# A change to a kernel

A Trainium2 kernel in raw Bass. Each change is traced through the code before it is run; then its result is given, and at the end why.

## The inputs

From the reference program:

~~~python
D_MODEL = 1024
BATCH = 1
SEQ = 512
DEPTH = 1
LRU_WIDTH = 512
LRU_BLOCKS = 8
LRU_BD = LRU_WIDTH // LRU_BLOCKS
LRU_C = 8.0
CONV_W = 4
DIFF_HEADS = 4
DIFF_HD = 64
DIFF_QBLK = 128
SWA_HEADS = 8
SWA_KV_HEADS = 2
SWA_GROUP = SWA_HEADS // SWA_KV_HEADS
SWA_HD = 64
WINDOW = 128
SWA_BLK = WINDOW
N_BRANCHES = 3
BRANCH_WIDTH = 512
REL_BUCKETS = 32
REL_MAX_DIST = 128
N_ATTN_HEADS = DIFF_HEADS + SWA_HEADS
N_EXPERTS = 32
TOP_K = 4
D_FF = 1024
SWIGLU_LIMIT = 7.0
SWIGLU_ALPHA = 1.702
MOE_BLK = 128
NORM_EPS = 1e-6
NEG_INF = -1e30
IN_SPLITS = (LRU_WIDTH, LRU_WIDTH,
             DIFF_HEADS * 2 * DIFF_HD, DIFF_HEADS * 2 * DIFF_HD, DIFF_HEADS * 2 * DIFF_HD,
             SWA_HEADS * SWA_HD, SWA_KV_HEADS * SWA_HD, SWA_KV_HEADS * SWA_HD,
             N_BRANCHES * D_MODEL)
IN_WIDTH = sum(IN_SPLITS)
DN_HEADS = 8
DN_HEAD_DIM = 64
DN_WIDTH = DN_HEADS * DN_HEAD_DIM
DN_CONV = 3
DN_CHUNK = 64
ATT_GROUPS = ((128, 1), (512, 4), (2048, 16))
N_GROUPS = 3
def setup_inputs(seed=0):
    out = dict(first_inputs(seed))
    for name, value in second_inputs(seed + 1).items():
        if name != "x":
            out[name + "_2"] = value
    return out
def setup_inputs(seed=0):
    import zlib
    import numpy as np
    out = dict(_drawn_inputs(seed))
    spreads = {}
    factors = {'norm_mix': 5.698,
     'norm_ffn': 2.866,
     'conv_b': 3.281,
     'lru_ba': 8.0,
     'lru_bx': 8.0,
     'diff_qnorm': 8.0,
     'diff_knorm': 8.0,
     'diff_lambda': 4.247,
     'diff_subln': 38.121,
     'swa_qnorm': 8.0,
     'swa_knorm': 8.0,
     'swa_sinks': 200.0,
     'b_router': 14.574,
     'b1': 8.0,
     'b2': 42.304,
     'dn_out_norm_w_2': 21.092,
     'attn_q_norm_w_2': 23.759,
     'attn_k_norm_w_2': 22.407,
     'norm2_w_2': 6.488}
    for name, (base, spread) in spreads.items():
        noise = np.random.default_rng([zlib.crc32(name.encode()), seed]).standard_normal(out[name].shape)
        drawn = base * np.exp(spread * noise) if base else spread * noise
        out[name] = jnp.asarray(drawn.astype(out[name].dtype))
    for name, factor in factors.items():
        out[name] = (out[name] * factor).astype(out[name].dtype)
    return out
~~~

## The kernel

This version passes the check below. Parts that the changes do not touch are left out, as marked.

~~~python
from contextlib import ExitStack, contextmanager
import math
import numpy as np
import concourse.bass as bass
from concourse import mybir
F32 = mybir.dt.float32
U32 = mybir.dt.uint32
I32 = mybir.dt.int32
F32R = mybir.dt.float32r
ACT = mybir.ActivationFunctionType
ALU = mybir.AluOpType
AX = mybir.AxisListType
P = 128
T = 512
TT = T // P
D = 1024
DK = D // P
# ... lines 18 to 22 left out
E = 32
TOPK = 4
DFF = 1024
# ... lines 26 to 118 left out
    for name, (_, n) in COLS.items():
# ... lines 120 to 129 left out
    at = -(-nc.sbuf_base // 32) * 32
    full = stack.enter_context(nc.sbuf_tensor(name, shape, F32))
    return full, nc.alloc_sbuf_tensor_at(name + "_part", shape, F32R, offset=at)
def product(nc, out, x, y, start, stop, gives=None):
    first = nc.tensor.matmul(out, x[0], y[0], start=start, stop=False)
# ... lines 135 to 138 left out
class WeightRing:
    def __init__(self, nc, ctx):
        self.nc = nc
        self.buf, self.part = twin(nc, ctx, "weight_ring", [P, 12, UNIT_F])
        self.loaded = [ctx.enter_context(nc.semaphore(f"weights_loaded{s}")) for s in range(8)]
# ... lines 144 to 176 left out
        for _ in range(n):
# ... lines 178 to 222 left out
def build(nc, a, out):
    ctx = ExitStack()
    with ctx:
        dma_ok = ctx.enter_context(nc.allow_non_contiguous_dma(reason="weight tiles are strided"))
        ring = WeightRing(nc, ctx)
        def sb(stack, name, shape, dt=F32):
            return stack.enter_context(nc.sbuf_tensor(name, shape, dt))
        x_tok, x_part = twin(nc, ctx, "x_tok", [P, TT, D])
        xn_tok, xn_part = twin(nc, ctx, "xn_tok", [P, TT, D])
        cols = sb(ctx, "cols", [P, NCOLS])
        const_w = sum(n for _, n in CONST_W)
        const = sb(ctx, "const", [P, const_w])
        small = sb(ctx, "small", [P, 64])
        ps = ctx.enter_context(nc.psum_tensor("ps", [P, 8, 512], F32))
        K = {}
        at = 0
# ... lines 239 to 241 left out
        ident, head_sum, ones = K["ident"], K["head_sum"], K["ones"]
# ... lines 243 to 246 left out
        def stage(*names):
            with ExitStack() as s:
                sems = [s.enter_context(nc.semaphore(n)) for n in names]
                with nc.Block() as block:
                    yield [block] + sems
                nums = [x.num for x in sems]
                nc.all_engine_barrier(sems_to_clear=range(min(nums), max(nums) + 1))
# ... lines 254 to 258 left out
        ring.slots = 4
# ... lines 260 to 267 left out
        ring.add_pair(wide(w_in, 2560), DK, 512, by_rows=False)
# ... lines 269 to 310 left out
        gate_rows = sb(first_block, "gate_rows", [P, 2, D])
        def reset_ring():
            nums = [s.num for s in ring.loaded + [ring.used, ring.rounded, ring.split]]
            nc.all_engine_barrier(sems_to_clear=range(min(nums), max(nums) + 1))
# ... lines 315 to 327 left out
            def _(sp):
                sp.dma_start(c_raw, a["columns"][:, 0:DK]).then_inc(c_loaded, 16)
                for c in range(DK):
                    sp.dma_start(ring.buf[:, 4 + c, :], w_ada[P * c:P * c + P, 0:2048]).then_inc(tile_loaded[c], 16)
                    if c == 1:
                        sp.dma_start(cols[:, :], a["columns"]).then_inc(small_loaded, 16)
                for t in range(TT):
                    sp.dma_start(x_tok[:, t, :], a["x"][0, P * t:P * t + P, :]).then_inc(x_loaded[t], 16)
                sp.wait_ge(c_loaded, 16)
                sp.wait_ge(cond_ready, 1)
                ring.load(sp, 2)
# ... lines 339 to 357 left out
            def _(pe):
                pe.wait_ge(const_loaded, 16)
                for b in range(16):
                    pe.wait_ge(mod_summed, b // 8 + 1)
                    last = nc.tensor.matmul(ps[:, 0, b:b + 1], mod_sum[:, P * b:P * b + P], ones[:, 0:1], start=True, stop=True)
                last.then_inc(picked, 1)
# ... lines 364 to 410 left out
        NORM = ["norm_summed", "norm_rooted", "norm_rows", "norm_turned", "norm_full", "norm_odd", "norm_hi", "norm_lo"]
# ... lines 412 to 464 left out
        xn_flat = xn_tok[:, :, :].rearrange("p t d -> p (t d)")
        def chan(buf, at_, n=BC, w=T):
# ... lines 467 to 927 left out
        def stream(hT, elements, batches, units, order, sq, factors, v_turn, stats, s_buf, p_turned, sub=None, merge=None, side=None, lse_of=None, mods=None):
# ... lines 929 to 950 left out
            with stage("group_ready", "bank_free0", "bank_free1", "squared", "summed", "rooted", "factors_ready", "spread_ready",
# ... lines 952 to 1155 left out
                def _(act):
# ... lines 1157 to 1269 left out
                    def round_weights():
                        act.wait_ge(weights_ready, 1)
                        nc.scalar.activation(lse_of["parts"][0:8], lse_of["turned"], ACT.Copy).then_inc(shares_rounded, 1)
# ... lines 1273 to 1312 left out
                def _(dve):
# ... lines 1314 to 1444 left out
                    def split_weights():
                        dve.wait_ge(shares_rounded, 1)
                        nc.vector.tensor_tensor(lse_of["parts"][32:40], lse_of["turned"], lse_of["parts"][0:8], ALU.subtract).then_inc(shares_split, 1)
# ... lines 1448 to 1503 left out
        def merge_elements(elements, sources, gates_first=()):
            unit = max([e["unit"] for e in elements], default=-1) + 1
            first = []
# ... lines 1507 to 1578 left out
        order = lay_out(elements, batches, units, subs=[4 * h + 3 for h in range(4)], room_after=("weigh", 15), out_after=("evict", 15),
                        gate_after=("scale", 2, 1), mods=8, after=[[("evict", 15)], [("sub_mul", 3), ("score", 23)], [("read", 23)]])
# ... lines 1581 to 1596 left out
                def _(sp):
                    ring.load(sp, 6 * NB)
# ... lines 1599 to 1667 left out
                def _(sp):
                    if load_x is not None:
                        sp.dma_start(x_tok[:, :, :], load_x.rearrange("(t p) d -> p t d", p=P)).then_inc(x_loaded, 16)
                    for dst, src in more:
                        sp.dma_start(dst, src).then_inc(more_loaded, 16)
                    ring.load(sp, 4)
                    if more:
                        sp.wait_ge(more_loaded, 16 * len(more))
# ... lines 1676 to 1694 left out
                def _(act):
                    for k in range(DK):
                        nc.scalar.activation(hi[:, k, :], full[:, k, :], ACT.Copy).then_inc(rounded, 1)
                    for j in range(2):
                        ring.ahead("act", act, first_unit + 2 * j + 2)
                        for t in range(TT):
                            act.wait_ge(x_ready, 4 * j + t + 1)
                            nc.scalar.activation(ring.buf[:, 11 - 4 * j, 512 * t:512 * t + 512], x_tok[:, t, 512 * j:512 * j + 512], ACT.Square,
                                                 accum_out=small[:, 4 * j + t:4 * j + t + 1])
# ... lines 1704 to 1735 left out
        slot_hot = sb(moe, "slot_hot", [P, TOPK * TT, P])
# ... lines 1737 to 1777 stand in the diff
                    sp.wait_ge(h_ready, t + 1)
# ... lines 1779 to 1790 stand in the diff
                    if k >= 4:
# ... lines 1792 to 1795 left out
                def turn_back(t):
                    if t >= 2:
                        pe.wait_ge(h_ready, t - 1)
# ... lines 1799 to 1817 left out
                pe.wait_ge(chosen_ready, 1)
                nc.tensor.matmul(ps[:, 1, 0:E * TT + E], K["before"], chosen[:, :, :].rearrange("p t e -> p (t e)"), start=True, stop=False)
                nc.tensor.matmul(ps[:, 1, 0:E * TT + E], ones, chosen_before[:, :, :].rearrange("p t e -> p (t e)"), start=False, stop=True)\
                    .then_inc(places_ready, 1)
                pe.wait_ge(rows_made, 2 * TOPK)
                for j in range(TOPK * TT):
                    pe.wait_ge(slots_ready, j + 1)
# ... lines 1825 to 1840 stand in the diff
                    act.wait_ge(norm_turned, k + 1)
                    nc.scalar.activation(hfT[:, k, :], ps[:, k % 4, :], ACT.Identity, scale=mod_cols[:, 32 + k:33 + k],
                                         bias=mod_cols[:, 24 + k:25 + k]).then_inc(hf_even, 1)
                    if k in (2, 4):
                        round_first(1 + k // 2)
                act.wait_ge(turned_logits, 1)
                nc.scalar.activation(logits_t[:, :], ps[0:E, 4, :], ACT.Copy).then_inc(logits_copied, 1)
                for t in range(TT):
                    act.wait_ge(h_turned, t + 1)
                    nc.scalar.activation(h_out[:, t, :], h_banks(t), ACT.Copy).then_inc(h_ready, 1)
                act.wait_ge(hot_made, 1)
                for j in range(TOPK):
# ... lines 1853 to 1862 stand in the diff
                nc.vector.scalar_tensor_tensor(mod_cols[:, 32:40], mod_cols[:, 32:40], 1.0, col("norm_ffn", 0, 8), ALU.add, ALU.mult)
# ... lines 1864 to 1919 left out
                for j in range(TOPK * TT):
                    nc.vector.tensor_scalar(slot_hot[:, j, :], K["slot_iota"], slot_of[:, j // TT, j % TT:j % TT + 1], None, ALU.is_equal)\
                        .then_inc(slots_ready, 1)
                nc.vector.tensor_copy(most[:, :], small[:, 12:13])
                for j in range(TOPK):
                    nc.vector.tensor_tensor(placed[:, j], hot[:, j], logits[:, :, :], ALU.mult)
                dve.drain()
# ... lines 1927 to 1934 stand in the diff
                nc.vector.reciprocal(small[:, 4:4 + TT], small[:, 0:TT])
                dve.drain()
                nc.vector.tensor_tensor(soft[:, :, :], soft[:, :, :], small[:, 4:4 + TT].unsqueeze(2).to_broadcast([P, TT, TOPK]), ALU.mult)
                dve.drain()
                for j in range(TOPK):
                    nc.vector.tensor_tensor(placed[:, j], hot[:, j], soft[:, :, j:j + 1].to_broadcast([P, TT, E]), ALU.mult)
# ... lines 1941 to 1963 stand in the diff
            class Turn:
                def __init__(self, r, k, e, s):
                    self.first, self.last = s == 0, s == 12 * E - 4
# ... lines 1967 to 2005 left out
            def meet(eng, count):
                eng.drain()
                eng.nop().then_inc(joined, 1)
                eng.wait_ge(joined, count)
# ... lines 2010 to 2015 left out
# ... lines 2016 to 2022 stand in the diff
                def load_b1(e):
                    row = b1[e:e + 1, :] if isinstance(e, int) else b1[bass.ds(e, 1), :]
                    for r in range(2):
                        sp.dma_start(b1_full[r:P:32, :], row.rearrange("e (n f) -> (e n) f", n=4)).then_inc(b1_loaded, 16)
# ... lines 2027 to 2058 left out
                    each_turn(sp, prologue, turn)
# ... lines 2060 to 2070 stand in the diff
                def one_round(r):
                    if rounds:
                        pool.wait_ge(table_read, r + 1)
# ... lines 2074 to 2094 left out
            def on_tensor(pe):
# ... lines 2096 to 2100 left out
                def up(t):
# ... lines 2102 to 2107 left out
                    for k in range(DK):
                        h = t.half(k)
                        w_hi, w_lo = hi_half(h), lo_half(h)
                        x_hi, x_lo = xg_hi[:, k, :], xg_lo[:, k, :]
                        pe.wait_ge(w_split, h[0] + 1)
                        for n in range(4):
# ... lines 2114 to 2119 stand in the diff
                        pe.wait_ge(b2_added, 4)
                    for m in range(4):
# ... lines 2122 to 2125 left out
                        for k in range(2):
                            x_hi, x_lo = (x[:, 2 * m + k, :] for x in (hid_hi, hid_lo))
                            for n in range(2):
                                f = slice(512 * n, 512 * n + 512)
                                last = product(nc, ps[:, 6 + n, :], (x_hi, x_lo), (w_hi[:, k, f], w_lo[:, k, f]),
# ... lines 2131 to 2141 stand in the diff
                        if j == 0:
                            pe.wait_ge(hot_ready, t.block)
                        last = nc.tensor.matmul(ps[:, 5, 0:2 * E], slot_hot[:, j, :], hot_row[:, j // TT, j % TT].rearrange("p a e -> p (a e)"),
# ... lines 2145 to 2163 stand in the diff
                        turn_inputs(1 - t.parity, t.nth_after)
                    if not t.first:
# ... lines 2166 to 2177 left out
            def on_scalar(act):
# ... lines 2179 to 2191 left out
                def read_out(t):
                    buf = 1 - t.parity
                    act.wait_ge(y_free, t.i)
                    act.wait_ge(used, t.half(3 if t.last else 11)[0] + (1 + free0))
                    nc.scalar.activation(y_out[:, buf, :], ps[:, 6:8, :].rearrange("p b n -> p (b n)"), ACT.Copy).then_inc(y_read, 1)
                def prologue(t):
                    round_b1(t.i)
                    if rounds:
                        for o in range(4):
                            round_half(t, o)
# ... lines 2202 to 2207 stand in the diff
                            act.wait_ge(turned, t.i * 2 + (s - 1))
                            nc.scalar.activation(hid_hi[:, 4 * s:4 * s + 4, :],
                                                 ps[:, 4 + s, :].rearrange("p (c n) -> p c n", c=4), ACT.Copy).then_inc(hid_rounded, 1)
                    if not t.last:
# ... lines 2212 to 2215 left out
                        for s in range(2):
                            act.wait_ge(glu_ready, t.i * 2 + (s + 1))
                            half = slice(512 * s, 512 * s + 512)
                            nc.scalar.activation(glu[:, half], glu[:, half], ACT.Gelu_apprx_sigmoid).then_inc(act_ready, 1)
                        if t.more:
                            round_inputs(t.i + 2)
                        if not t.first:
                            for o in range(12, 16):
                                round_half(t, o)
# ... lines 2225 to 2235 stand in the diff
                    dve.wait_ge(w_rounded, h[0] + 1)
                    nc.vector.tensor_tensor(lo_half(h), full_half(h), hi_half(h), ALU.subtract).then_inc(w_split, 1)
                def split_b1(n):
                    dve.wait_ge(b1_rounded, n + 2)
                    nc.vector.scalar_tensor_tensor(b1_parts[:, :], b1_full[:, :], K["b1_low"], b1_parts[:, :], ALU.mult, ALU.subtract)\
                        .then_inc(b1_ready, 1)
                def split_inputs(n):
                    for s in range(2):
                        dve.wait_ge(xg_rounded, n * 2 + (s - 1))
                        last = nc.vector.tensor_tensor(xg_lo[:, 4 * s:4 * s + 4, :], ps[:, 4 + s, :].rearrange("p (c n) -> p c n", c=4),
                                                       xg_hi[:, 4 * s:4 * s + 4, :], ALU.subtract)
# ... lines 2247 to 2253 stand in the diff
                        nc.vector.tensor_scalar(slot_of[:, :, :], slot_of[:, :, :], -float(P), None, ALU.add)
                        dve.drain()
                        for j in range(TOPK * TT):
                            nc.vector.tensor_scalar(slot_hot[:, j, :], K["slot_iota"], slot_of[:, j // TT, j % TT:j % TT + 1], None, ALU.is_equal)
                        dve.drain().then_inc(hot_ready, 1)
                        dve.wait_ge(table_ready, t.block)
                        dve.wait_ge(y_free, t.i + 2)
# ... lines 2261 to 2268 stand in the diff
                        for o in range(4):
                            split_half(t, o)
                    else:
# ... lines 2272 to 2278 stand in the diff
                            dve.wait_ge(hid_rounded, t.i * 2 + (s - 1))
                            nc.vector.tensor_tensor(hid_lo[:, 4 * s:4 * s + 4, :],
                                                    ps[:, 4 + s, :].rearrange("p (c n) -> p c n", c=4),
                                                    hid_hi[:, 4 * s:4 * s + 4, :], ALU.subtract).then_inc(hid_ready, 1)
# ... lines 2283 to 2288 stand in the diff
                        for s in range(2):
                            pairs = ps[:, 2 * s:2 * s + 2, :].rearrange("p b (n two) -> p b n two", two=2)
                            half = slice(512 * s, 512 * s + 512)
                            nc.vector.tensor_scalar(glu[:, half].rearrange("p (b n) -> p b n", b=2), pairs[:, :, :, 0], LIMIT, None,
                                                    ALU.min).then_inc(glu_ready, 1)
# ... lines 2294 to 2301 stand in the diff
                            half = slice(512 * s, 512 * s + 512)
                            dve.wait_ge(act_ready, t.i * 2 + (s + 1))
                            nc.vector.scalar_tensor_tensor(lin[:, half], lin[:, half], 1.0, glu[:, half], ALU.add, ALU.mult)\
# ... lines 2305 to 2310 left out
                with when_needed(dve):
# ... lines 2312 to 2319 stand in the diff
        pass_sems = ["hot_ready", "table_ready", "table_read", "x_turned", "xg_rounded", "xg_ready", "up_read",
# ... lines 2321 to 2336 stand in the diff
                sp.wait_ge(y_stored[0], 16 * (E // 2 - 1))
                sp.wait_ge(y_stored[1], 16 * (E // 2 - 2))
                sp.dma_start(y_of[0], rows_of(0)).then_inc(first_rows, 16)
                sp.wait_ge(halves_used, 12 * E - 4)
                sp.wait_ge(y_stored[1], 16 * (E // 2 - 1))
                sp.dma_start(y_of[1], rows_of(1)).then_inc(second_rows, 16)
# ... lines 2343 to 2346 left out
                for t in range(TT):
                    sp.dma_start(y_of[3][:, t, :], rows_of(3)[:, t, :]).then_inc(last_rows[t], 16)
                sp.wait_ge(second_added, 1)
                for u, (tile, dims) in enumerate(first_tiles):
                    sp.dma_start(ring.view(ring.buf, u, dims), tile).then_inc(tiles_loaded, 16)
# ... lines 2352 to 2365 stand in the diff
                    act.wait_ge(x_ready, t + 1)
# ... lines 2367 to 2372 stand in the diff
                dve.wait_ge(first_rows, 16)
# ... lines 2374 to 2402 left out
        ring.limit = None
# ... lines 2404 to 2451 left out
            def _(sp):
                for _ in range(2):
                    ring.landed_before(sp)
                sp.dma_start(x_mid.rearrange("(t p) d -> p t d", p=P), x_tok[:, :, :]).then_inc(x_stored, 16)
                sp.dma_start(w_ab, w_in2[:, 2048:2080].rearrange("(k p) n -> p k n", p=P)).then_inc(ab_loaded, 16)
                sp.dma_start(masks[:, :, :], a["joins"].rearrange("p (m i) -> p m i", i=HD)).then_inc(ab_loaded, 16)
                ring.load(sp, 8)
                sp.wait_ge(ab_loaded, 32)
                sp.wait_ge(x_stored, 16)
# ... lines 2461 to 2661 left out
        joined, kbg = room[8:10], room[10:12]
# ... lines 2663 to 2976 left out
            def _(sp):
                ring.load(sp, 2)
            @block.tensor
            def _(pe):
                for n, t in enumerate(tiles_in_order):
                    pe.wait_ge(rows_ready, n + 1)
                    for c in range(BC):
                        last = nc.tensor.transpose(ps[:, 4 + n, P * c:P * c + P], v_tok[:, t, P * c:P * c + P], ident)
                    last.then_inc(turned, 1)
            @block.scalar
            def _(act):
                for pair in tile_pairs:
                    nc.scalar.activation(v_tok[:, pair, :], dn_out[:, pair, :], ACT.Square).then_inc(squared, 1)
                act.wait_ge(sums_ready, 1)
                nc.scalar.activation(roots, sums, ACT.Sqrt, scale=1.0 / HD, bias=col("eps")).then_inc(rooted, 1)
                ring.ahead("act", act, first_unit)
                for n, t in enumerate(tiles_in_order):
                    act.wait_ge(turned, n + 1)
                    act.wait_ge(rows_ready, TT)
                    nc.scalar.activation(dn_out[:, :, P * t:P * t + P], ps[:, 4 + n, :].rearrange("p (c n) -> p c n", c=BC), ACT.Copy)
# ... lines 2997 to 3081 left out
        order = lay_out(elements, batches, units, out_after=("evict", 23), after=[[], [("w_sum",)]], lse=True)
# ... lines 3083 to 3100 left out
            def _(sp):
                ring.load(sp, FFC)
# ... lines 3103 to 3180 left out
            def _(pe):
                for j in range(ND):
                    w = ring.take(pe)
                    pe.wait_ge(hid_split, j + 1)
                    for t in range(TT):
                        for h in range(2):
                            for k in range(2):
                                tok = slice(P * t, P * t + P)
                                last = product(nc, ps[:, 2 * t + h, :], (hid_hi2[:, j % 4, k, tok], actT_lo[:, 2 * j + k, tok]),
                                               cols_of(w, k, 512 * h, 512), j == 0 and k == 0, j == ND - 1 and k == 1)
                        if j == ND - 1:
                            last.then_inc(down_ready, 1)
                    if j < ND - 1:
                        last.then_inc(ring.used, 1)
            @block.scalar
            def _(act):
                for j in range(ND):
                    if j >= 4:
                        act.wait_ge(ring.used, first_down - ring.base + j - 3)
                    nc.scalar.activation(hid_hi2[:, j % 4], actT[:, 2 * j:2 * j + 2, :], ACT.Copy).then_inc(hid_rounded, 1)
                    ring.ahead("act", act, first_down + j + 1)
            @block.vector
            def _(dve):
                for j in range(ND):
                    dve.wait_ge(hid_rounded, j + 1)
                    nc.vector.tensor_tensor(actT_lo[:, 2 * j:2 * j + 2, :], actT[:, 2 * j:2 * j + 2, :], hid_hi2[:, j % 4], ALU.subtract)\
                        .then_inc(hid_split, 1)
                    ring.ahead("dve", dve, first_down + j + 1)
                for t in range(TT):
                    dve.wait_ge(down_ready, t + 1)
                    nc.vector.tensor_tensor(x_tok[:, t, :], x_tok[:, t, :], ps[:, 2 * t:2 * t + 2, :].rearrange("p b n -> p (b n)"),
                                            ALU.add).then_inc(rows_ready, 1)
            @block.sync
            def _(sp):
                ring.load(sp, ND)
                for t in range(TT):
                    sp.wait_ge(rows_ready, t + 1)
                    sp.dma_start(out[0, P * t:P * t + P, :], x_tok[:, t, :]).then_inc(stored, 16)
                sp.wait_ge(stored, 16 * TT)
# ... lines 3220 to 3230 left out
    order = [0, 1, 2, 3] + [4 + 4 * g + j for g in range(2) for j in SWA_ORDER]
# ... lines 3232 to 3253 left out
~~~

## The check

Each version is built for the chip and then run in the instruction-level simulator with its race detector on. The run must end, and the outputs must be finite and agree with the reference within bounds. A version can fail by a data race, a semaphore race, a deadlock, NaN or inf, wrong values, a read of memory that it has not written, or a refusal by the build. The simulator fills memory that was never written with NaN and refuses most reads of bytes that still belong to an earlier tile.

## Change 1, to the kernel above

~~~diff
--- before.py
+++ after.py
@@ -1737,41 +1737,49 @@
         h_rows = nc.dram_tensor("h_rows", (T, D), F32).ap()
         x_rows = sb(moe, "gathered_rows", [P, 2, D])
         y_rows = nc.dram_tensor("y_rows", (TOPK * T, D), F32).ap()
-        router = ctx.enter_context(ExitStack())
-        hfT = sb(router, "hfT", [P, DK, T])
-        logits_t = sb(router, "logits_turned", [E, T])
-        logits = sb(router, "logits", [P, TT, E])
-        w_router = sb(router, "w_router_rows", [P, DK, E])
-        b2_sb = sb(router, "b2_rows", [E, D])
-        chosen = sb(router, "chosen", [P, TT + 1, E])
-        chosen_before = sb(router, "chosen_before", [P, TT + 1, E])
-        weight_te = sb(router, "weight_te", [P, TT, E])
-        hot = sb(router, "hot", [P, TOPK, TT, E])
-        placed = sb(router, "placed", [P, TOPK, TT, E])
-        top = sb(router, "top", [P, TT, 8])
-        top_at = sb(router, "top_at", [P, TT, 8], U32)
-        top_atf = sb(router, "top_atf", [P, TT, 8])
-        pairs_at = sb(router, "pairs_at", [P, TT, 4])
-        weight_et, bias_rows2 = xn_flat[0:E, 0:T], xn_flat[0:E, T:T + D]
+        experts = ctx.enter_context(ExitStack())
+        xg_hi = sb(experts, "gathered_hi", [P, DK, P], F32R)
+        xg_lo = sb(experts, "gathered_lo", [P, DK, P], F32R)
+        b1_pick = sb(experts, "b1_pick", [P, 1], F32R)
+        b1_full = sb(experts, "b1_full", [P, 512])
+        b1_parts = sb(experts, "b1_parts", [P, 512], F32R)
+        glu = sb(experts, "glu", [P, DFF])
+        lin = sb(experts, "lin", [P, DFF])
+        hid_hi = sb(experts, "hidden_hi", [P, DK, P], F32R)
+        hid_lo = sb(experts, "hidden_lo", [P, DK, P], F32R)
+        y_out = sb(experts, "expert_out", [P, 2, D])
+        top_at = sb(experts, "top_at", [P, TT, 8], U32)
+        hfT = ring.buf[:, 4:6, :].rearrange("p s n -> p (s n)").rearrange("p (k t) -> p k t", k=DK)
+        y_flat = y_out[:, :, :].rearrange("p a d -> p (a d)")
+        by_tile = lambda at, n, w: y_flat[:, at:at + n * w].rearrange("p (t e) -> p t e", t=n)
+        by_choice = lambda at: y_flat[:, at:at + TOPK * TT * E].rearrange("p (j t e) -> p j t e", j=TOPK, t=TT)
+        logits, weight_te = by_tile(0, TT, E), by_tile(128, TT, E)
+        chosen, chosen_before = by_tile(256, TT + 1, E), by_tile(416, TT + 1, E)
+        hot, placed = by_choice(576), by_choice(1088)
+        top, top_atf, pairs_at = by_tile(1600, TT, 8), by_tile(1632, TT, 8), by_tile(1664, TT, 4)
+        logits_t = lin[0:E, 0:T]
+        w_router = lin[:, T:T + DK * E].rearrange("p (k e) -> p k e", k=DK)
+        b2_sb = glu[0:E, :]
+        xn_part_flat = xn_part[:, :, :].rearrange("p t d -> p (t d)")
+        w_parts, b2_parts = xn_part_flat[0:3 * E, 0:T], xn_part_flat[0:3 * E, T:T + D]
+        bias_rows2 = xn_flat[0:E, T + D:T + 2 * D]
         iota_e = K["slot_iota"][:, 0:E].unsqueeze(1).to_broadcast([P, TT, E])
-        def read_tables(nc, dve):
+        def read_tables(nc, dve, made=None):
             nc.vector.tensor_scalar(spare[:, :], ps[:, 5, E:2 * E], float(TOPK * T), None, ALU.add)
             dve.drain()
             nc.vector.scalar_tensor_tensor(x_at[:, :], spare[:, :], float(1 - TOPK), ps[:, 5, 0:E], ALU.add, ALU.max)
+            if made is not None:
+                dve.drain().then_inc(made, 1)
             nc.vector.scalar_tensor_tensor(y_at[:, :], ps[:, 5, 0:E], float(TOPK), spare[:, :], ALU.mult, ALU.add)
-        with stage(*NORM, "tables_loaded", "first_rounded", "hf_even", "hf_odd", "h_turned", "h_ready", "h_stored", "turned_logits", "logits_copied",
-                   "logits_ready", "hot_made", "rows_made", "tops_ready", "exps_ready", "chosen_ready", "places_ready", "slots_ready", "table_ready",
-                   "weights_ready", "weights_turned") as (
-                block, *norm_sems, tables_loaded, first_rounded, hf_even, hf_odd, h_turned, h_ready, h_stored, turned_logits, logits_copied,
-                logits_ready, hot_made, rows_made, tops_ready, exps_ready, chosen_ready, places_ready, slots_ready, table_ready,
-                weights_ready, weights_turned):
+        def route(norm_sems, tables_loaded, first_rounded, hf_even, hf_odd, h_turned, h_ready, h_stored, turned_logits, logits_copied,
+                  logits_ready, hot_made, rows_made, tops_ready, exps_ready, chosen_ready, places_ready, slots_ready, table_ready,
+                  weights_ready, weights_turned, tables_made, rows_cleared, bias_made, parts_rounded, parts_ready):
             norm_turned = norm_sems[3]
             norm_root, norm_factors, norm_rows, _, _, _ = norm_steps(norm_sems, (0, 1, 2, 3), None, None, None, None, None)
             norm_ready = norm_sems[2]
             hf = lambda k: (hf_odd if k % 2 else hf_even, k // 2 + 1)
             h_banks = lambda t: ps[:, 2 + 4 * (t % 2):4 + 4 * (t % 2), :].rearrange("p b n -> p (b n)")
-            @block.sync
-            def _(sp):
+            def on_sync(sp):
                 sp.dma_start(w_router[:, :, :], a["w_router"][0].rearrange("(k p) e -> p k e", p=P)).then_inc(tables_loaded, 16)
                 sp.dma_start(b2_sb[:, :], a["b2"][0]).then_inc(tables_loaded, 16)
                 for t in range(TT):
@@ -1779,12 +1787,10 @@
                     sp.dma_start(h_rows[P * t:P * t + P, :], h_out[:, t, :]).then_inc(h_stored, 16)
                 ring.settle(sp)
                 sp.wait_ge(h_stored, 16 * TT)
-            @block.gpsimd
-            def _(pool):
+            def on_gpsimd(pool):
                 nc.gpsimd.memset(x_rows[:, :, :], 0.0)
-                pool.drain()
-            @block.tensor
-            def _(pe):
+                pool.drain().then_inc(rows_cleared, 1)
+            def on_tensor(pe):
                 def turn(k):
                     if k == 0:
                         pe.wait_ge(norm_ready, TT)
@@ -1825,16 +1831,17 @@
                     last = nc.tensor.matmul(ps[:, 5, 0:2 * E], slot_hot[:, j, :], hot_row[:, j // TT, j % TT].rearrange("p a e -> p (a e)"),
                                             start=(j == 0), stop=(j == TOPK * TT - 1))
                 last.then_inc(table_ready, 1)
+            def turn_weights(pe):
                 pe.wait_ge(weights_ready, 1)
                 for t in range(TT):
-                    last = nc.tensor.transpose(ps[0:E, 4, P * t:P * t + P], weight_te[:, t, :], ident)
+                    last = nc.tensor.transpose(ps[0:E, 6, P * t:P * t + P], weight_te[:, t, :], ident)
                 last.then_inc(weights_turned, 1)
-            @block.scalar
-            def _(act):
+            def on_scalar(act, clear_bias):
                 def round_first(o):
                     act.wait_ge(ring.loaded[ring.slot(moe_at + o)], ring.landed(moe_at + o))
                     nc.scalar.activation(ring.part[:, 8 + o, :], ring.buf[:, o, :], ACT.Copy).then_inc(first_rounded, 1)
                 norm_root(act, True)
+                clear_bias(act)
                 round_first(0)
                 round_first(1)
                 for k in range(0, DK, 2):
@@ -1853,10 +1860,19 @@
                     nc.scalar.activation(hot_row[:, j, :, 1, :], hot[:, j], ACT.Copy, scale=float(j - TOPK * T)).then_inc(rows_made, 1)
                 act.wait_ge(tops_ready, 1)
                 nc.scalar.activation(soft[:, :, :], soft[:, :, :], ACT.Exp).then_inc(exps_ready, 1)
+                act.wait_ge(bias_made, 1)
+                for r in range(2):
+                    nc.scalar.activation(b2_parts[E * r:E * r + E, :], bias_rows2, ACT.Copy).then_inc(parts_rounded, 1)
+            def round_weights(act):
                 act.wait_ge(weights_turned, 1)
-                nc.scalar.activation(weight_et, ps[0:E, 4, :], ACT.Copy)
-            @block.vector
-            def _(dve):
+                for r in (0, 2):
+                    nc.scalar.activation(w_parts[E * r:E * r + E, :], ps[0:E, 6, :], ACT.Copy).then_inc(parts_rounded, 1)
+            def split_weights(dve):
+                dve.wait_ge(parts_rounded, 4)
+                nc.vector.tensor_tensor(w_parts[E:2 * E, :], ps[0:E, 6, :], w_parts[0:E, :], ALU.subtract)
+                nc.vector.tensor_tensor(b2_parts[2 * E:3 * E, :], bias_rows2, b2_parts[0:E, :], ALU.subtract)
+                dve.drain().then_inc(parts_ready, 1)
+            def on_vector(dve):
                 def split_first(o):
                     dve.wait_ge(first_rounded, o + 1)
                     nc.vector.tensor_tensor(ring.part[:, o, :], ring.buf[:, o, :], ring.part[:, 8 + o, :], ALU.subtract)
@@ -1927,8 +1943,10 @@
                 nc.vector.tensor_reduce(soft[:, :, :].rearrange("p t j -> p j t"), placed[:, :, :, :], AX.X, ALU.add)
                 dve.drain()
                 nc.vector.tensor_tensor(soft[:, :, :], soft[:, :, :], top[:, :, 0:1].to_broadcast([P, TT, TOPK]), ALU.subtract).then_inc(tops_ready, 1)
+                nc.vector.tensor_tensor(bias_rows2, b2_sb, gate_rows[0:E, 1, :], ALU.mult).then_inc(bias_made, 1)
                 dve.wait_ge(table_ready, 1)
-                read_tables(nc, dve)
+                read_tables(nc, dve, tables_made)
+                dve.drain().then_inc(tables_made, 1)
                 dve.wait_ge(exps_ready, 1)
                 nc.vector.tensor_reduce(small[:, 0:TT], soft[:, :, :], AX.X, ALU.add)
                 dve.drain()
@@ -1941,23 +1959,11 @@
                 dve.drain()
                 nc.vector.tensor_reduce(weight_te[:, :, :].rearrange("p t e -> p (t e)"), placed[:, :, :, :].rearrange("p j t e -> p (t e) j"), AX.X, ALU.add)
                 dve.drain().then_inc(weights_ready, 1)
-                nc.vector.tensor_tensor(bias_rows2, b2_sb[:, :], gate_rows[0:E, 1, :], ALU.mult)
-        router.close()
-        experts = ctx.enter_context(ExitStack())
-        xg_hi = sb(experts, "gathered_hi", [P, DK, P], F32R)
-        xg_lo = sb(experts, "gathered_lo", [P, DK, P], F32R)
-        b1_pick = sb(experts, "b1_pick", [P, 1], F32R)
-        b1_full = sb(experts, "b1_full", [P, 512])
-        b1_parts = sb(experts, "b1_parts", [P, 512], F32R)
-        glu = sb(experts, "glu", [P, DFF])
-        lin = sb(experts, "lin", [P, DFF])
-        hid_hi = sb(experts, "hidden_hi", [P, DK, P], F32R)
-        hid_lo = sb(experts, "hidden_lo", [P, DK, P], F32R)
-        y_out = sb(experts, "expert_out", [P, 2, D])
+            return (on_sync, on_gpsimd, on_tensor, on_scalar, on_vector), (turn_weights, round_weights, split_weights)
         LIMIT = 7.0
         gathered = [ctx.enter_context(nc.semaphore(f"gathered{n}")) for n in range(2)]
         y_stored = [ctx.enter_context(nc.semaphore(f"y_stored{n}")) for n in range(2)]
-        def experts_pass(rounds, prefetched, sems, joined):
+        def experts_pass(rounds, prefetched, sems, joined, routed=None):
             free0 = 0 if prefetched else 8
             HALVES = 12 * E
             slot0 = moe_at % 4 // 2 if prefetched else 0
@@ -2016,7 +2022,9 @@
             (hot_ready, table_ready, table_read, x_turned, xg_rounded, xg_ready, up_read,
              glu_ready, act_ready, hidden_ready, turned, hid_rounded, hid_ready, y_read, y_free,
              b1_loaded, b1_rounded, b1_ready, w_rounded, w_split, b2_summed, b2_added, used, *loaded) = sems
-            b2_banks = lambda t: ps[:, (0, 2, 6, 6)[t]:(0, 2, 6, 6)[t] + 2, :]
+            b2_banks = ps[:, 6:8, :]
+            if not rounds:
+                tables_made, rows_cleared, h_ready, h_stored, parts_ready, (turn_weights, round_weights, split_weights) = routed
             b1 = a["b1"][0]
             before = 16 * (E // 2) if rounds else 0
             def on_sync(sp):
@@ -2060,11 +2068,17 @@
             def on_gpsimd(pool):
                 def gather(r, e):
                     pool.wait_ge(x_turned, r * E + e + 1)
+                    if e == 0 and not rounds:
+                        pool.wait_ge(rows_cleared, 1)
+                        pool.wait_ge(h_stored, 16 * TT)
+                        pool.wait_ge(tables_made, 1)
                     nc.gpsimd.indirect_dma_start(x_rows[:, e % 2, :], None, h_rows,
                                                  bass.IndirectOffsetOnAxis(x_at[:, e:e + 1], 0), bounds_check=T - 1, oob_is_err=False)\
                         .then_inc(gathered[e % 2], 16)
                 def scatter(r, e):
                     pool.wait_ge(y_read, r * E + e + 2)
+                    if e == 0 and not rounds:
+                        pool.wait_ge(tables_made, 2)
                     nc.gpsimd.indirect_dma_start(y_rows, bass.IndirectOffsetOnAxis(y_at[:, e:e + 1], 0), y_out[:, e % 2, :], None,
                                                  bounds_check=TOPK * T - 1, oob_is_err=False)\
                         .then_inc(y_stored[e % 2], 16)
@@ -2114,6 +2128,8 @@
                             f = slice(512 * n, 512 * n + 512)
                             last = product(nc, ps[:, n, :], (x_hi, x_lo), (w_hi[:, f], w_lo[:, f]), False, k == DK - 1)
                         last.then_inc(used, 1)
+                        if t.first and not rounds and k % 2 == 0:
+                            output_bias(k // 2)
                 def down(t):
                     pe.wait_ge(y_read, t.i)
                     if not rounds:
@@ -2131,11 +2147,10 @@
                                                m == 0 and k == 0, m == 3 and k == 1)
                         last.then_inc(used, 1)
                 def output_bias(t_):
-                    if t_ == 3:
-                        pe.wait_ge(b2_added, 3)
+                    pe.wait_ge(*((b2_added, t_) if t_ else (parts_ready, 1)))
                     for j in range(2):
-                        last = nc.tensor.matmul(b2_banks(t_)[:, j, :], weight_et[:, P * t_:P * t_ + P],
-                                                bias_rows2[:, 512 * j:512 * j + 512], start=True, stop=True)
+                        last = nc.tensor.matmul(b2_banks[:, j, :], w_parts[:, P * t_:P * t_ + P],
+                                                b2_parts[:, 512 * j:512 * j + 512], start=True, stop=True)
                     last.then_inc(b2_summed, 1)
                 def prologue(t):
                     for j in range(TOPK * TT if rounds else 0):
@@ -2145,19 +2160,16 @@
                                                 start=(j == 0), stop=(j == TOPK * TT - 1))
                     if rounds:
                         last.then_inc(table_ready, 1)
+                        pe.wait_ge(table_read, t.block)
                     else:
-                        output_bias(0)
-                        output_bias(1)
-                    if rounds:
-                        pe.wait_ge(table_read, t.block)
+                        pe.wait_ge(tables_made, 2)
+                        pe.wait_ge(h_ready, TT)
                     turn_inputs(0, t.nth)
                     if not rounds:
-                        output_bias(2)
+                        turn_weights(pe)
                 def turn(t):
                     if not t.last:
                         up(t)
-                    if t.first and not rounds:
-                        output_bias(3)
                     if not t.first:
                         pe.wait_ge(hid_ready, t.i * 2)
                     if t.more:
@@ -2202,6 +2214,8 @@
                     else:
                         act.nop().then_inc(w_rounded, 4)
                     round_inputs(t.i + 1)
+                    if not rounds:
+                        round_weights(act)
                 def turn(t):
                     if not t.first:
                         for s in range(2):
@@ -2225,11 +2239,14 @@
                     if not t.first:
                         read_out(t)
                 with when_needed(act):
-                    nc.scalar.activation(b1_full[:, :], const[:, 0:512], ACT.Copy, scale=0.0).then_inc(b1_rounded, 1)
-                    nc.scalar.activation(b1_pick[:, :], K["b1_pick"], ACT.Copy)
-                    act.drain()
-                    act.nop().then_inc(y_read, 1)
+                    if rounds:
+                        clear_bias(act)
                     each_turn(act, prologue, turn)
+            def clear_bias(act):
+                nc.scalar.activation(b1_full[:, :], const[:, 0:512], ACT.Copy, scale=0.0).then_inc(b1_rounded, 1)
+                nc.scalar.activation(b1_pick[:, :], K["b1_pick"], ACT.Copy)
+                act.drain()
+                act.nop().then_inc(y_read, 1)
             def on_vector(dve):
                 def split_half(t, o):
                     h = t.half(o)
@@ -2247,7 +2264,7 @@
                     last.then_inc(xg_ready, 1)
                 def add_bias(t_):
                     dve.wait_ge(b2_summed, t_ + 1)
-                    nc.vector.tensor_tensor(x_tok[:, t_, :], x_tok[:, t_, :], b2_banks(t_).rearrange("p b n -> p (b n)"), ALU.add)\
+                    nc.vector.tensor_tensor(x_tok[:, t_, :], x_tok[:, t_, :], b2_banks.rearrange("p b n -> p (b n)"), ALU.add)\
                         .then_inc(b2_added, 1)
                 def prologue(t):
                     if rounds:
@@ -2261,8 +2278,6 @@
                         read_tables(nc, dve)
                         dve.drain().then_inc(table_read, 1)
                     if not rounds:
-                        add_bias(0)
-                        add_bias(1)
                         dve.drain().then_inc(up_read, 1)
                     split_b1(t.i)
                     if rounds:
@@ -2272,7 +2287,7 @@
                         nc.vector.engine_nop().then_inc(w_split, 4)
                     split_inputs(t.i + 1)
                     if not rounds:
-                        add_bias(2)
+                        split_weights(dve)
                 def turn(t):
                     if not t.first:
                         for s in range(2):
@@ -2283,6 +2298,8 @@
                     if not t.last:
                         for o in range(4, 11):
                             split_half(t, o)
+                            if t.first and not rounds and o in (5, 7, 8, 10):
+                                add_bias((5, 7, 8, 10).index(o))
                         if t.more:
                             split_b1(t.i + 1)
                         dve.wait_ge(used, t.half(7)[0] + (1 + free0))
@@ -2294,8 +2311,6 @@
                             last = nc.vector.tensor_scalar(lin[:, half].rearrange("p (b n) -> p b n", b=2), pairs[:, :, :, 1], -LIMIT, LIMIT,
                                                            ALU.max, ALU.min)
                         last.then_inc(up_read, 1)
-                        if t.first and not rounds:
-                            add_bias(3)
                         split_half(t, 11)
                         dve.drain()
                         for s in range(2):
@@ -2312,8 +2327,7 @@
                     if rounds:
                         nc.vector.engine_nop().then_inc(up_read, 1)
                     each_turn(dve, prologue, turn)
-            return on_sync, on_gpsimd, on_tensor, on_scalar, on_vector
-        reset_ring()
+            return on_sync, on_gpsimd, on_tensor, on_scalar, on_vector, clear_bias
         rooms = lambda n: ring.buf[:, n:n + 2, :].rearrange("p s n -> p (s n)").rearrange("p (t d) -> p t d", t=TT)
         y_of = [xn_tok[:, :, :], rooms(0), rooms(2), rooms(8)]
         junk = rooms(10)
@@ -2321,16 +2335,24 @@
                      "glu_ready", "act_ready", "hidden_ready", "turned", "hid_rounded", "hid_ready", "y_read", "y_free",
                      "b1_loaded", "b1_rounded", "b1_ready", "w_rounded", "w_split", "b2_summed", "b2_added", "halves_used"]
         first_tiles = ring.units[block2_at:block2_at + 2]
-        with stage(*pass_sems, *[f"late_{n}" for n in pass_sems], *[f"late_tiles_loaded{n}" for n in range(8)], "joined",
-                   "first_rows", "second_rows", "third_rows", *[f"last_rows{t}" for t in range(TT)], "second_added", "x_ready", "tiles_loaded") as (
+        route_sems = ["tables_loaded", "first_rounded", "hf_even", "hf_odd", "h_turned", "h_ready", "h_stored", "turned_logits", "logits_copied",
+                      "logits_ready", "hot_made", "rows_made", "tops_ready", "exps_ready", "chosen_ready", "places_ready", "slots_ready", "table_made",
+                      "weights_ready", "weights_turned", "tables_made", "rows_cleared", "bias_made", "parts_rounded", "parts_ready"]
+        with stage(*pass_sems, *[f"tiles_loaded{n}" for n in range(8)], *[f"late_{n}" for n in pass_sems], *[f"late_tiles_loaded{n}" for n in range(8)],
+                   *NORM, *route_sems, "joined", "first_rows", "second_rows", "third_rows", *[f"last_rows{t}" for t in range(TT)], "second_added", "x_ready", "tiles_loaded") as (
                 block, *sems):
             n = len(pass_sems)
-            joined, first_rows, second_rows, third_rows, *last_rows, second_added, x_ready, tiles_loaded = sems[2 * n + 8:]
-            of_pass = experts_pass(0, True, sems[0:n] + ring.loaded[0:8], joined)
-            of_rounds = experts_pass(T // P - 1, False, sems[n:2 * n + 8], joined)
+            of_route = 2 * n + 16 + len(NORM)
+            routing = sems[of_route:of_route + len(route_sems)]
+            joined, first_rows, second_rows, third_rows, *last_rows, second_added, x_ready, tiles_loaded = sems[of_route + len(route_sems):]
+            of_router, in_pass = route(sems[2 * n + 16:of_route], *routing)
+            tables_made, rows_cleared, h_ready, h_stored, parts_ready = (routing[route_sems.index(n)] for n in ("tables_made", "rows_cleared", "h_ready", "h_stored", "parts_ready"))
+            of_pass = experts_pass(0, True, sems[0:n + 8], joined, (tables_made, rows_cleared, h_ready, h_stored, parts_ready, in_pass))
+            of_rounds = experts_pass(T // P - 1, False, sems[n + 8:2 * n + 16], joined)
             halves_used = sems[n - 1]
             @block.sync
             def _(sp):
+                of_router[0](sp)
                 of_pass[0](sp)
                 of_rounds[0](sp)
                 rows_of = lambda j: y_rows[:, :].rearrange("(t p j) d -> j p t d", p=P, j=TOPK)[j]
@@ -2352,14 +2374,17 @@
                 sp.wait_ge(tiles_loaded, 32)
             @block.gpsimd
             def _(pool):
+                of_router[1](pool)
                 of_pass[1](pool)
                 of_rounds[1](pool)
             @block.tensor
             def _(pe):
+                of_router[2](pe)
                 of_pass[2](pe)
                 of_rounds[2](pe)
             @block.scalar
             def _(act):
+                of_router[3](act, of_pass[5])
                 of_pass[3](act)
                 of_rounds[3](act)
                 for t in range(TT):
@@ -2367,6 +2392,7 @@
                     nc.scalar.activation(junk[:, t, :], x_tok[:, t, :], ACT.Square, accum_out=small[:, 8 + t:9 + t])
             @block.vector
             def _(dve):
+                of_router[4](dve)
                 of_pass[4](dve)
                 of_rounds[4](dve)
                 total, gate = y_of[0], gate_rows[:, 1, :]
~~~

### Trace

1. Hunks in order.
   - Allocation: the `router` tiles disappear. `experts` tiles are made first and `top_at` is the one extra. `hfT` becomes a view of `ring.buf[:, 4:6]`, other router arrays become views of `y_out`, `lin` and `glu`, and the bias operands lie in `xn_part`/`xn_tok`.
   - `read_tables` gains an increment in the middle. The router stage becomes `route(...)`, which returns five engine functions and three helpers.
   - Router gpsimd, tensor, scalar and vector: `rows_cleared`, bank 4 to bank 6 for turned weights, `parts_rounded`, `parts_ready`, `bias_made`, `tables_made`.
   - `experts_pass`: `routed`, `b2_banks` fixed at banks 6 and 7, new waits before the first gather and scatter, `output_bias` moved into `up`, `add_bias` moved between splits, `clear_bias` lifted out.
   - Final stage: `reset_ring()` removed, eight new `tiles_loaded` semaphores, `NORM` and `route_sems` added, router calls put before the pass calls.

2. View sizes. `y_flat` has 2·1024 = 2048 columns. `logits` takes 0–128, `weight_te` 128–256, `chosen` 256–416 (5·32), `chosen_before` 416–576, `hot` 576–1088 (4·4·32), `placed` 1088–1600, then `top` 1600–1632, `top_atf` 1632–1664, `pairs_at` 1664–1680. They are disjoint and inside. `lin` holds `logits_t` in 0–512 and `w_router` in 512–768. `hfT` needs 8·512 = 4096 columns; `rooms` views two ring rows as TT·D = 4096, so it fits exactly. Allocation over the old expert set grows only by `top_at`, 128 bytes; the total cannot be formed.

3. Semaphore slices. `pass_sems` has n = 23 names. The stage gives 23+8, 23+8, the norm names, 25 route names, then 11. `sems[0:n + 8]` ends in the eight `tiles_loaded`, `sems[n + 8:2 * n + 16]` is the late set, and `of_route = 2 * n + 16 + len(NORM)`. The parameters of `route` match `route_sems` in order, with `table_made` serving as `table_ready`. Does the generator's `n` overwrite 23? A generator has its own scope, so `sems[n - 1]` remains `halves_used`. The total is about 106 plus ring and gather semaphores, below the 256 on the core, of which some are reserved.

4. Removed reset. Could stale `ring.loaded` values satisfy the pass? The pass now counts on the fresh `tiles_loaded` semaphores, which start at 0 as the cleared ones did. Formerly the pass itself dirtied `ring.loaded` after the reset, so a later clear had to exist; it lies in omitted lines. Nothing printed contradicts it.

5. `hfT` against weight loads. Sync runs `of_router[0]` first and ends it with `sp.wait_ge(h_stored, 16 * TT)`. A store waits on `h_ready`, which follows `h_turned`, after the transposes of `hfT`. TensorE matmuls complete in program order, as the Trainium skill states in its TensorE page, so the earlier logits reads are finished too. New loads into rows 4 and 5 therefore come after. `round_first` touches rows 0–3 and 8–11. The placement of `h_out` is omitted.

6. `xn` regions. `w_parts` is columns 0–512, `b2_parts` 512–1536, `bias_rows2` 1536–2560. Does an earlier reader of `xn_tok` remain? The DVE write follows the logits, which descend from the transposes on PE. Could `h_out` lie there? The earlier `weight_et` write at columns 0–512 had no order with `h_stored`, and four tiles of 1024 would cover that place; this makes the overlap improbable, without showing the definition.

7. Bias arithmetic. ACT writes b_hi to rows 0–32 and 32–64; DVE writes b_lo to rows 64–96. ACT writes w_hi to rows 0 and 64; DVE writes w_lo to rows 32–64. The K = 96 product is hi·hi + lo·hi + hi·lo. Partition starts are 0, 32 and 64. The first subtraction has one PSUM input; the second has two SBUF inputs, both starting at partition 0. PE operands are F32R written by rounding copies and subtractions. Every row has a writer before `parts_ready`.

8. Bias ordering. `bias_made` rides on the product; ACT then makes two copies (`parts_rounded` 2). `round_weights` waits `weights_turned` and brings it to 4. DVE waits 4, writes, drains, increments `parts_ready`. Can ACT and DVE cross? ACT issues `exps_ready` before waiting on `bias_made`; DVE issues `bias_made` before waiting on `exps_ready`. No cycle.

9. PSUM handover. `turn_weights` writes bank 6 after `pe.wait_ge(h_ready, TT)`, so ACT's reads of the odd `h_banks` are over. The tables in bank 5 are read before the second `tables_made`, which PE awaits before `turn_inputs` uses banks 4 and 5. Banks 0–3: bank 0 logits and bank 1 places were consumed by DVE before that same count, banks 2 and 3 by ACT before `h_ready`. ACT and DVE never read bank 6 together, since DVE waits for four completed copies. Closed.

10. First gather and scatter. Pool waits `rows_cleared` 1, `h_stored` 64 and `tables_made` 1. The first `tables_made` is a drain after `x_at`, the second a drain after `y_at`; the scatter awaits 2. Four DMAs share `h_stored`, which is safe because the wait takes the full 64; the Trainium skill's DMA page says an intermediate value identifies no landed bytes. No PE router line waits on a gather.

11. Startup for a cycle. PE prologue: tables, h, gather, `turn_inputs`, then `turn_weights`. ACT prologue: bias rounding, `round_inputs`, then `round_weights`. DVE: `split_b1`, `split_inputs`, then `split_weights`. The same order on all three lets each wait be met. Sync's `load_b1` comes after `h_stored`, whose ACT increments lie in the router. `clear_bias` runs once for the first pass, earlier, and writes tiles no router view uses.

12. First `up`, by hand. k = 0: `used`, then bias 0 needs `parts_ready`. DVE splits 4 and 5, then `add_bias(0)` needs only that. k = 2: bias 1 needs `b2_added` 1, made after split 5. k = 3 frees a half that rounding 7 may need, if hi rows repeat every four as rows 8–11 suggest. DVE's split 7 then `add_bias(1)` gives 2. k = 4 increments `used` before bias 2 waits for 2, so half 8 can go on; split 8 and `add_bias(2)` give 3. k = 6 increments `used` before bias 3 waits for 3; splits 9 and 10 need k = 5 and 6 at most, and `add_bias(3)` gives 4. No cycle. Banks 6 and 7 are rewritten only after the preceding addition completes, and `down` waits `b2_added` 4.

13. Reuse of router views. The first write into `y_out` is `read_out`, on ACT after `round_weights`. That follows `weights_turned`, hence `weights_ready` after a DVE drain, hence all DVE reads of `placed`, `top` and `hot`; ACT's own `hot` reads are earlier and PE's `chosen` reads too. `glu` and `lin` are rewritten after PE's first `up` and DVE's own product. The `w_split` increment of 4 follows several drains after `split_first`, and DVE had waited `first_rounded`, so both weight halves are visible to PE.

14. Weighing. No certain fault was found. The riskiest access is the new placement of `hfT` in ring rows 4 and 5, closed for loads by `sp.wait_ge(h_stored, 16 * TT)`; the omitted place of `h_out` and the omitted later ring clear leave residual doubt. The forecast is a pass.

Verdict before the run: it passes the check (chance of passing: 79 in 100).

### Result

The version passed the check. It also gave the right result on a Trainium2 chip.

## Why change 1 passed

A near version failed with a data race:

~~~text
RaceCondition: Single-core race (core 0)
READ(h_rows) without proper synchronization with prior op WRITE(h_rows) that updates h_stored to 16, but this READ only waited on h_stored >= 0 since its last clear or decrement (4 increments before that are not counted). Both are SDMA packets (numbered per (queue, engine) ring, over the whole run, in the order their producers registered them): prior is packets on HWDGE queue of SP (qSPDynamicHW) engines 0,1,2,3,4,5,6,7,8,9,10,11,12,13,14,15 (#65 on engine 0); current is packet #72 on SWDGE queue 0 (qPoolDynamic) engine 0: different DMA queues, and nothing but a waited semaphore orders packets [cut]
[cut]
~~~

From that version to this one (the hunks that bear on the fault; 2 others are left out):

~~~diff
--- before.py
+++ after.py
@@ -2024,5 +2025,5 @@
             b2_banks = ps[:, 6:8, :]
             if not rounds:
-                tables_made, rows_cleared, h_ready, parts_ready, (turn_weights, round_weights, split_weights) = routed
+                tables_made, rows_cleared, h_ready, h_stored, parts_ready, (turn_weights, round_weights, split_weights) = routed
             b1 = a["b1"][0]
             before = 16 * (E // 2) if rounds else 0
@@ -2070,4 +2071,5 @@
                     if e == 0 and not rounds:
                         pool.wait_ge(rows_cleared, 1)
+                        pool.wait_ge(h_stored, 16 * TT)
                         pool.wait_ge(tables_made, 1)
                     nc.gpsimd.indirect_dma_start(x_rows[:, e % 2, :], None, h_rows,
@@ -2345,6 +2347,6 @@
             joined, first_rows, second_rows, third_rows, *last_rows, second_added, x_ready, tiles_loaded = sems[of_route + len(route_sems):]
             of_router, in_pass = route(sems[2 * n + 16:of_route], *routing)
-            tables_made, rows_cleared, h_ready, parts_ready = routing[20], routing[21], routing[5], routing[24]
-            of_pass = experts_pass(0, True, sems[0:n + 8], joined, (tables_made, rows_cleared, h_ready, parts_ready, in_pass))
+            tables_made, rows_cleared, h_ready, h_stored, parts_ready = (routing[route_sems.index(n)] for n in ("tables_made", "rows_cleared", "h_ready", "h_stored", "parts_ready"))
+            of_pass = experts_pass(0, True, sems[0:n + 8], joined, (tables_made, rows_cleared, h_ready, h_stored, parts_ready, in_pass))
             of_rounds = experts_pass(T // P - 1, False, sems[n + 8:2 * n + 16], joined)
             halves_used = sems[n - 1]
~~~

The change removes the boundary between the router stage and the expert stage, so Pool can reach its first gather while SP's stores to `h_rows` are still in flight. SP's own `sp.wait_ge(h_stored, 16 * TT)` holds back SP only. The line that keeps the gather right is Pool's `pool.wait_ge(h_stored, 16 * TT)`, placed before `nc.gpsimd.indirect_dma_start(x_rows[:, e % 2, :], None, h_rows,`.

The near version lacked that wait. Its message names a READ(h_rows) on the SWDGE queue against a WRITE(h_rows) on SP's queue, where the read "only waited on h_stored >= 0". `rows_cleared` covers the memset of `x_rows`, and `tables_made` covers the index table; neither reports a landed store. The other lines of that edit that bear on it only carry `h_stored` from `routing` into `experts_pass`.

The deciding rule, from the Trainium skill's page on DMA, is that a DMA that reads what an earlier DMA wrote is ordered by waiting for the first one's full completion count, and that placing both on the same queue or engine is not a substitute. TT is 4, so four stores of 16 each give 64, and only all four landing meets the wait. The message states the same rule: nothing but a waited semaphore orders packets on different queues. In the version before the change, the stage's closing `nc.all_engine_barrier`, after SP's wait, protected this read.

The trace in hindsight. The forecast was right. Step 10 decided it: it named the gather's three added waits and took `h_stored` at the full 64, the very line missing from the near version. It did not spell out that SP's wait cannot hold Pool.

One clause is false: step 11 speaks of ACT increments of `h_stored`, but ACT increments `h_ready`, and `h_stored` is incremented by SP's stores. The order that step 11 drew from it still holds.

Step 14 ranked `hfT` in the ring rows as the riskiest access, while the near run shows the `h_rows` read was the one that broke. Steps 4, 5, 6 and 12 leaned on left-out lines: the later ring clear, the uses of `hfT` and rows 4 and 5, the place of `h_out`, and which halves share a part row. The simulator pass settles these for the checked run, and the chip result was right as well.

To carry over. When a stage boundary between a DRAM store and an indirect gather of the same tensor is removed, check that the gather's own issuing engine waits for the stores' full completion count, or for a signal or barrier behind the storing engine's own wait for that count; a wait on the storing engine alone, or on the index table, does not order the read.
